# A change to a kernel

A Trainium2 kernel in raw Bass. Each change is traced through the code before it is run; then its result is given, and at the end why.

## The inputs

From the reference program:

~~~python
D_MODEL = 1024
BATCH = 1
SEQ = 128
DEPTH = 4
DEC_BATCH = 1
DEC_SEQ = 512
PAST_LEN = 128
GRID_W = 64
N_MIXERS = 3
N_HEADS = 16
N_KV_HEADS = 4
HEAD_DIM = D_MODEL // N_HEADS
Q_PER_KV = N_HEADS // N_KV_HEADS
QKV_DIM = (N_HEADS + 2 * N_KV_HEADS) * HEAD_DIM
WINDOW = 128
BLOCK = 128
ROPE_THETA = 10000.0
POOL_WINDOWS = (2, 4, 8, 16)
N_POOL_GROUPS = 4
POOL_GROUP_DIM = D_MODEL // N_POOL_GROUPS
N_FFT_GROUPS = 4
FFT_GROUP_DIM = D_MODEL // N_FFT_GROUPS
D_FF = ((8 * D_MODEL // 3 + 127) // 128) * 128
CONV_W = 3
EPS = 1e-6
NEG_INF = -1e30
N_ATTN_LAYERS = (DEPTH + 2) // 3
N_POOL_LAYERS = (DEPTH + 1) // 3
N_FFT_LAYERS = DEPTH // 3
kernel_name = 'hybrid_diffusion_prefix_trunk_step'
_drawn_inputs = setup_inputs
def setup_inputs(seed: int = 0) -> dict:
    key = jax.random.key(seed)
    ks = jax.random.split(key, 24)
    def nrm(k, shape, scale=1.0):
        return jax.random.normal(k, shape, jnp.float32) * scale
    cache_shape = (DEC_BATCH, N_ATTN_LAYERS, PAST_LEN, N_KV_HEADS, HEAD_DIM)
    return {
        'x_prompt': nrm(ks[0], (BATCH, SEQ, D_MODEL)),
        'x_sample': nrm(ks[1], (DEC_BATCH, DEC_SEQ, D_MODEL)),
        'cache_k': nrm(ks[2], cache_shape),
        'cache_v': nrm(ks[3], cache_shape),
        'c': nrm(ks[4], (DEC_BATCH, D_MODEL)),
        'c_ctx': nrm(ks[5], (D_MODEL,)),
        'norm_mix': 1.0 + nrm(ks[6], (DEPTH, D_MODEL), 0.1),
        'norm_ffn': 1.0 + nrm(ks[7], (DEPTH, D_MODEL), 0.1),
        'ada_w': nrm(ks[8], (DEPTH, D_MODEL, 6 * D_MODEL), 0.5 * D_MODEL ** -0.5),
        'ada_b': nrm(ks[9], (DEPTH, 6 * D_MODEL), 0.02),
        'attn_w_qkv': nrm(ks[10], (N_ATTN_LAYERS, D_MODEL, QKV_DIM), D_MODEL ** -0.5),
        'attn_q_norm': 1.0 + nrm(ks[11], (N_ATTN_LAYERS, HEAD_DIM), 0.1),
        'attn_k_norm': 1.0 + nrm(ks[12], (N_ATTN_LAYERS, HEAD_DIM), 0.1),
        'attn_sink': nrm(ks[13], (N_ATTN_LAYERS, N_HEADS)),
        'attn_w_o': nrm(ks[14], (N_ATTN_LAYERS, N_HEADS * HEAD_DIM, D_MODEL), (N_HEADS * HEAD_DIM) ** -0.5),
        'pool_w': nrm(ks[15], (N_POOL_LAYERS, N_POOL_GROUPS, POOL_GROUP_DIM, POOL_GROUP_DIM), POOL_GROUP_DIM ** -0.5),
        'pool_scale': 1.0 + nrm(ks[16], (N_POOL_LAYERS, D_MODEL), 0.1),
        'fnet_w': nrm(ks[17], (N_FFT_LAYERS, D_MODEL, D_MODEL), D_MODEL ** -0.5),
        'ffn_w_in': nrm(ks[18], (DEPTH, D_MODEL, 2 * D_FF), D_MODEL ** -0.5),
        'ffn_conv_w': nrm(ks[19], (DEPTH, CONV_W, 2 * D_FF), CONV_W ** -0.5),
        'ffn_conv_b': nrm(ks[20], (DEPTH, 2 * D_FF), 0.02),
        'ffn_w_out': nrm(ks[21], (DEPTH, D_FF, D_MODEL), D_FF ** -0.5),
    }
def setup_inputs(seed=0):
    import zlib
    import numpy as np
    out = dict(_drawn_inputs(seed))
    spreads = {}
    factors = {'cache_k': 3.174, 'attn_q_norm': 8.0, 'attn_sink': 8.0, 'ffn_conv_b': 5.079}
    for name, (base, spread) in spreads.items():
        noise = np.random.default_rng([zlib.crc32(name.encode()), seed]).standard_normal(out[name].shape)
        drawn = base * np.exp(spread * noise) if base else spread * noise
        out[name] = __import__('jax').numpy.asarray(drawn.astype(out[name].dtype))
    for name, factor in factors.items():
        out[name] = (out[name] * factor).astype(out[name].dtype)
    return out
~~~

## The kernel

This version passes the check below. Parts that the changes do not touch are left out, as marked.

~~~python
from contextlib import ExitStack
import numpy as np
import concourse.bass as bass
from concourse import mybir
F32 = mybir.dt.float32
F32R = mybir.dt.float32r
ALU = mybir.AluOpType
ACT = mybir.ActivationFunctionType
P = 128
D = 1024
KT = D // P
LAT, CTX = 512, 128
LAT0, CTX0 = 1, 514
NT = 644
NH = NT // 2
DEPTH = 4
KINDS = ("attn", "pool", "fnet", "attn")
HD = 64
# ... lines 19 to 22 left out
AW = 256
NCH = 6 * D // AW
CT = AW // P
# ... lines 26 to 34 left out
FIRST_CHUNKS = 2 * D // AW
# ... lines 36 to 52 left out
def build(nc, t):
    with ExitStack() as ctx:
        def sb(name, shape, dt=F32, stack=None):
            return (stack or ctx).enter_context(nc.sbuf_tensor(name, shape, dt))
        def sem(name):
            return ctx.enter_context(nc.semaphore(name))
        x = sb("x", [P, KT, NT])
        h_hi = sb("h_hi", [P, KT, NT], F32R)
        h_lo = sb("h_lo", [P, KT, NT], F32R)
# ... lines 62 to 65 left out
        ada_rows = sb("ada_rows", [P, AW])
# ... lines 67 to 102 left out
        with ExitStack() as a:
            qkv = sb("qkv", [P, 12, NT], F32, a)
# ... lines 105 to 111 left out
            prob = [[sb(f"prob{s}{hd}", [P, 512], F32, a) for hd in range(2)] for s in range(2)]
            probT = [[sb(f"probT{s}{hd}", [P, 512], F32, a) for hd in range(2)] for s in range(2)]
# ... lines 114 to 130 left out
        assert stage_store is not None and tmp_store is not None
        ps = ctx.enter_context(nc.psum_tensor("ps", [P, 8, 512], F32))
        INV_LAT, INV_CTX, ADA_ROWS, ADA_COLS = 4, 5, 6, 7
        SUMS = slice(256, 266)
        Q0, K0, V0 = 4, 2, 0
# ... lines 136 to 153 left out
        qkv_out = sem("qkv_out")
# ... lines 155 to 164 left out
        ada_row = sem("ada_row")
        ada_col = sem("ada_col")
        ada_done = sem("ada_done")
# ... lines 168 to 171 left out
        qk_ready = sem("qk_ready")
# ... lines 173 to 175 left out
        max_made = sem("max_made")
# ... lines 177 to 181 left out
        oh_made = sem("oh_made")
# ... lines 183 to 196 left out
        out_sent = sem("out_sent")
# ... lines 198 to 200 left out
        def sq_base(layer, second):
            return SQ0[layer] + (KT + (10 if KINDS[layer] == "attn" else 0) if second else 0)
        def low_base(layer, second):
            return KT * (2 * layer + second - (layer > 1 or (layer == 1 and second)))
        def rms_base(layer, second):
            return RMS0[layer] + (1 + (10 if KINDS[layer] == "attn" else 0) if second else 0)
# ... lines 207 to 212 left out
        def z_product(s):
            return ps[:].rearrange("p b n -> p (b n)")[:, (4 + 2 * s) * 512:(4 + 2 * s) * 512 + 5 * P]
        def product(s):
            return ps[:, 2 * s:2 * s + 2, 0:NH]
        units = []
        for layer, kind in enumerate(KINDS):
            if kind == "attn":
# ... lines 220 to 222 left out
            elif kind == "fnet":
# ... lines 224 to 228 left out
        CONSTS = ((cond, "cond"), (ada_bias, "ada_bias"), (gains, "gains"), (pool_scale, "pool_scale"),
                  (pick, "pick"), (two_heads, "two_heads"), (ident, "ident"), (conv, "conv"),
                  (head_gain, "head_gain"), (sink, "sink"))
        JOINED = ((LAT0, CTX0 - LAT0, 0), (CTX0, CTX, 1))
        PADS = ((0, LAT0), (LAT0 + LAT, 1), (CTX0 + CTX, NT - CTX0 - CTX))
        N_SETUP = 5 + 2 * len(PADS)
        STAGE_IN = (5, 5, 5, 10)
        TOKEN_BLOCKS = [LAT0 + P * n for n in range(LAT // P)] + [CTX0]
# ... lines 237 to 242 stand in the diff
            def load_unit(u, par, k, src):
                if not isinstance(u, int) or u >= 2:
                    sp.wait_ge(lo_made, u - 1)
                sp.dma_start(w_raw[par][:, 0:k, :], src).then_inc(raw_in[par], 16)
            def load_units(u0, n):
                for u in range(u0, u0 + n):
                    k, arr, row = units[u]
                    load_unit(u, u % 2, k, arr[row].rearrange("p (k c) -> p k c", k=k))
            def load_chunk(c, par, src):
                if not isinstance(c, int) or c >= 2:
                    sp.wait_ge(ada_mm, c - 1)
                sp.dma_start(ada_w[par][:], src).then_inc(ada_in[par], 16)
            def chunk_rows(c):
                return t["ada_w"][c].rearrange("p (k c) -> p k c", k=KT)
            def looped(arr, k, row):
                return arr[bass.ds(row, 1)].rearrange("a p (k c) -> p (a k) c", k=k)
            for dst, src in CONSTS:
                sp.dma_start(dst[:], t[src]).then_inc(const_in, 16)
            load_units(0, 2)
            for c in range(2):
                load_chunk(c, c, chunk_rows(c))
            sp.dma_start(x[:], t["x"]).then_inc(x_in, 16)
            for c in range(2, FIRST_CHUNKS):
                load_chunk(c, c % 2, chunk_rows(c))
            for layer, kind in enumerate(KINDS):
                u0 = UNIT0[layer]
                if layer and kind != "pool":
                    load_units(u0, 2)
                    sp.wait_ge(unit_done, u0)
                a = layer // 3
                if kind == "attn":
                    for dst, src in ((rope_cos[:], t["rope_cos"]), (rope_sin[:], t["rope_sin"]),
                                     (band[:], t["band"]), (ck[:], t["cache_k"][a]), (cv[:], t["cache_v"][a])):
                        sp.dma_start(dst, src).then_inc(stage_in, 16)
                elif kind == "fnet":
                    sp.dma_start(tab_raw[:, 0:6, :], t["dft"][4:10].rearrange("k p c -> p k c")).then_inc(tab_in[1], 16)
                    sp.dma_start(ctx_tab[:], t["dft_ctx"]).then_inc(ctx_tab_in, 16)
# ... lines 280 to 292 stand in the diff
                for half in range(2):
                    ub = u0 + MIX_UNITS[kind] + half * (2 * HALF + KT)
                    up_row = (2 * layer + half) * 2 * HALF
                    if half and layer + 1 < DEPTH and KINDS[layer + 1] == "fnet":
                        sp.wait_ge(pool_done, KT)
                        sp.dma_start(tab_raw[:, 6:10, :],
                                     t["dft"][0:4].rearrange("k p c -> p k c")).then_inc(tab_in[0], 16)
                    c0 = NCH * (layer + 1) + half * NCH // 2
                    with sp.Fori(0, HALF // 2) as i:
                        for n in range(4):
                            load_unit(i * 4 + (ub + n), n % 2, KT, looped(t["w_in"], KT, i * 4 + (up_row + n)))
                            if n % 2 and layer + 1 < DEPTH:
                                if kind == "pool":
                                    sp.wait_ge(pool_done, KT)
                                c = i * 2 + (c0 + n // 2)
                                load_chunk(c, n // 2, looped(t["ada_w"], KT, c))
                    load_units(ub + 2 * HALF - 2, 2)
                    if layer + 1 < DEPTH:
                        for c in range(c0 + HALF - 1, c0 + HALF + 1):
                            load_chunk(c, c % 2, chunk_rows(c))
                    with sp.Fori(0, KT // 2) as i:
# ... lines 314 to 316 left out
                    if half and layer + 1 < DEPTH and KINDS[layer + 1] == "pool":
                        sp.wait_ge(ada_mm, NCH * (layer + 2))
                        sp.dma_start(ada_w[0][:], t["w_pool"]).then_inc(w_pool_in, 16)
            for o in range(KT):
                wait_taken(sp, UNIT0[DEPTH] - KT + o)
                sp.dma_start(t["y"][:, o, :], x[:, o, :]).then_inc(out_sent, 16)
            sp.wait_ge(out_sent, 16 * (4 + KT))
        @block.gpsimd
        def _(pool):
# ... lines 326 to 333 left out
            for hx in (h_hi, h_lo):
# ... lines 335 to 345 left out
        def _(pe):
            def unit(u, par, k, rhs, ready=None, prior=None, middle=None):
                pe.wait_ge(lo_made, u + 1)
                if prior is None or not isinstance(prior, int) or prior > 0:
                    pe.wait_ge(taken[par], prior)
                for kk in range(k):
                    if middle and kk == k // 2:
                        middle()
                    if ready:
                        ready(kk)
                    b_hi, b_lo = rhs(kk)
                    for n, (w, b) in enumerate(((w_hi, b_hi), (w_hi, b_lo), (w_lo, b_hi))):
                        for hf in range(2):
                            mm = pe.matmul(ps[:, 2 * par + hf, 0:NH], w[par][:, kk, :],
                                           b[:, hf * NH:(hf + 1) * NH],
                                           start=(kk == 0 and n == 0), stop=(kk == k - 1 and n == 2))
                mm.then_inc(unit_done, 1)
            def h_tiles(kk):
                return h_hi[:, kk, :], h_lo[:, kk, :]
            def f_tiles(kk):
                return f_hi[:, kk, :], f_lo[:, kk, :]
            def unit_pair(u, layer, second):
                def tile(s, kk):
# ... lines 369 to 373 left out
                    for n, (w, b) in enumerate(((w_hi, h_hi), (w_hi, h_lo), (w_lo, h_hi))):
                        for hf in range(2):
                            mm = pe.matmul(ps[:, 2 * s + hf, 0:NH], w[s][:, kk, :],
                                           b[:, kk, hf * NH:(hf + 1) * NH],
                                           start=(kk == 0 and n == 0), stop=(kk == KT - 1 and n == 2))
                    if kk == KT - 1:
                        mm.then_inc(unit_done, 1)
# ... lines 381 to 390 left out
            def block_sums(src, sel, cols):
                for tb in range(5):
                    at = TOKEN_BLOCKS[tb]
                    c0 = SUMS.start + 2 * tb
                    mm = pe.matmul(ps[:, INV_CTX, c0:c0 + cols], src[:, at:at + P], sel, start=True, stop=True)
                return mm
            def turn_back(r):
                pe.wait_ge(inv_made, r + 1)
                for tb in range(5):
                    out = ps[:, INV_LAT, tb * P:(tb + 1) * P] if tb < 4 else ps[:, INV_CTX, 0:P]
                    mm = pe.transpose(out, inv_wide[:, tb, :], ident[:])
                mm.then_inc(inv_turned, 1)
            def sum_squares(layer, second):
# ... lines 404 to 407 left out
                if second and KINDS[layer] == "attn":
                    pe.wait_ge(ol_made, 40 * (layer // 3 + 1))
                block_sums(sq_sum, ones[:], 1).then_inc(sum_done, 1)
            def sum_heads(layer, i):
                a = layer // 3
                pe.wait_ge(sq_made, SQ0[layer] + KT + i + 1)
                pe.wait_ge(rstd_made, 2 * layer + 1)
                if i:
                    pe.wait_ge(qk_normed, 10 * a + i)
                block_sums(sq[i % 2], two_heads[:], 2).then_inc(heads_summed, 1)
            def turn_heads(layer, i):
                turn_back(RMS0[layer] + 1 + i)
            def ada_multiply(c, par, turn):
                pe.wait_ge(ada_in[par], turn * 16 + 16)
                if not isinstance(c, int) or c >= 1:
                    pe.wait_ge(ada_row, c)
                for r in range(2):
                    for j in range(4):
                        mm = pe.matmul(ps[32 * j:32 * j + 32, ADA_ROWS, 0:AW], cond_act[:, 4 * r + j, :],
                                       ada_w[par][:, 4 * r + j, :], start=(r == 0), stop=(r == 1),
                                       skip_group_check=True)
                mm.then_inc(ada_mm, 1)
            def ada_turn(c):
                pe.wait_ge(ada_row, c + 1)
                if not isinstance(c, int) or c >= 1:
                    pe.wait_ge(ada_done, c)
                for n in range(CT):
                    mm = pe.matmul(ps[:, ADA_COLS, 2 * n:2 * n + 2], ada_rows[:, n * P:(n + 1) * P], pick[:],
                                   start=True, stop=True)
                mm.then_inc(ada_col, 1)
            pe.wait_ge(const_in, 16 * len(CONSTS))
            pe.wait_ge(setup_done, N_SETUP)
            pe.wait_ge(cond_made, 1)
            for c in range(FIRST_CHUNKS):
                ada_multiply(c, c % 2, c // 2)
                if c:
                    ada_turn(c - 1)
# ... lines 445 to 473 stand in the diff
                            pe.wait_ge(v_ready, 2 * a + v)
                        for tb in range(5):
                            at = TOKEN_BLOCKS[tb]
                            mm = pe.transpose(ps[:, 6 + tb // 4, (tb % 4) * P:(tb % 4 + 1) * P],
                                              qkv[:, V0 + v, at:at + P], ident[:])
                        mm.then_inc(v_turned, 1)
                        if v == 0:
                            turn_heads(layer, 9)
                    pe.wait_ge(v_ready, 2 * (a + 1))
                    pe.wait_ge(stage_in, 16 * STAGE_IN[layer])
                    w0 = 40 * a
# ... lines 485 to 497 stand in the diff
                                           start=True, stop=True)
                            if nb < 4:
                                mm = pe.matmul(out[:, 384:512], q, ck[rows, ga, :], start=True, stop=True)
                            mm.then_inc(s_done, 1)
                    def turn(w):
                        nb, _ = WORK[w - w0]
                        for hd in range(2):
                            pe.wait_ge(p_ready, 2 * w + hd + 1)
                            if w == w0:
                                pe.wait_ge(qk_normed, 10 * (a + 1))
                            if w - w0 >= 1:
                                pe.wait_ge(pt_made, 2 * (w - 1) + hd + 1)
                            for b in BLOCKS[nb]:
                                mm = pe.transpose(ps[:, 4 + hd, b * P:(b + 1) * P],
                                                  prob[w % 2][hd][:, b * P:(b + 1) * P], ident[:])
                            mm.then_inc(t_done, 1)
                    def values(w):
                        nb, tile = WORK[w - w0]
                        ga = tile // 4
                        if w - w0 >= 2:
                            pe.wait_ge(ol_made, w - 1)
                        pe.wait_ge(pt_made, 2 * w + 2)
                        for b in BLOCKS[nb]:
# ... lines 521 to 527 stand in the diff
                    for w in range(w0, w0 + 42):
                        if w < w0 + 40:
                            scores(w)
                        if w - w0 >= 2:
# ... lines 532 to 544 stand in the diff
                        pe.wait_ge(w_pool_in, 16)
                        pe.wait_ge(hh_made, KT * 2 * layer + 2 * g + 2)
                        pe.wait_ge(rstd_made, 2 * layer + 1)
                        if n >= 2:
                            pe.wait_ge(z_made, n - 1)
                        for tb in range(5):
                            at = TOKEN_BLOCKS[tb]
                            for kk in range(2):
                                mm = pe.matmul(ps[:, 4 + 2 * par + tb // 4, (tb % 4) * P:(tb % 4 + 1) * P],
                                               h_whole[:, 2 * g + kk, at:at + P], ada_w[0][:, n, kk * P:(kk + 1) * P],
                                               start=(kk == 0), stop=(kk == 1))
                        mm.then_inc(z_done, 1)
                    def pooling(n):
# ... lines 558 to 560 left out
                        if n < 2:
                            wait_taken(pe, u0 - 2 + n)
                        else:
                            pe.wait_ge(pool_taken, n - 1)
                        for tb in range(5):
                            t0, t1 = POOL_SPAN[tb] if tb < 4 else (0, CTX)
                            mm = pe.matmul(ps[:, 2 * par + tb // 4, t0:t1], z[par][:, tb * P:(tb + 1) * P],
                                           pool_tab[:, g, POOL_AT[tb]:POOL_AT[tb] + t1 - t0],
                                           start=(tb in (0, 4)), stop=(tb in (3, 4)), skip_group_check=True)
                        mm.then_inc(pool_done, 1)
# ... lines 571 to 575 left out
                else:
                    pe.wait_ge(tabl_made, 2)
                    for g in range(4):
                        for tb in range(5):
# ... lines 580 to 590 left out
                            for kk in range(2):
                                for n, (hx, tab) in enumerate(((h_hi, tab_hi), (h_hi, tab_lo), (h_lo, tab_hi))):
                                    mm = pe.matmul(ps[:, 4 + tb % 4, :], hx[:, 2 * g + kk, at:at + P],
                                                   tab[:, kk, :], start=(kk == 0 and n == 0),
                                                   stop=(kk == 1 and n == 2))
                            mm.then_inc(ft_mm, 1)
# ... lines 597 to 600 left out
                        for c in range(2):
                            if g:
                                pe.wait_ge(ftl_made, 6 * (g - 1) + 4 + c + 1)
                            for tb in range(4):
                                for part in range(2):
                                    col = part * 256 + c * P
                                    for n, (ab, tab) in enumerate(((ab_hi, tab_hi), (ab_hi, tab_lo),
                                                                   (ab_lo, tab_hi))):
                                        pe.matmul(ps[:, 2 * c, :], ab[:, tb, col:col + P],
# ... lines 610 to 612 left out
                            for part in range(2):
                                col = part * 256 + c * P
                                mm = pe.matmul(ps[:, 2 * c + 1, 0:CTX], ab_ctx[:, col:col + P],
                                               ctx_tab[:, part * P:part * P + P], start=(part == 0),
                                               stop=(part == 1))
                            mm.then_inc(ft_mm, 1)
                    pe.wait_ge(ftl_made, 24)
                    for n in range(KT):
                        unit(u0 + n, n % 2, KT, h_tiles, None, (u0 + n) // 2)
                last = layer + 1 == DEPTH
                for half in range(2):
                    ub = u0 + MIX_UNITS[kind] + half * (2 * HALF + KT)
                    c0 = NCH * (layer + 1) + half * NCH // 2
# ... lines 626 to 628 left out
                    else:
                        unit(ub, 0, KT, h_tiles, None, ub // 2)
                        unit(ub + 1, 1, KT, h_tiles, None, ub // 2)
                    if not last:
                        ada_multiply(c0, 0, c0 // 2)
                    with pe.Fori(0, HALF // 2) as i:
                        for n in range(4):
                            u = ub + 2 + n
                            unit(i * 4 + u, n % 2, KT, h_tiles, None, i * 2 + u // 2)
                            if not last:
                                c = c0 + n // 2
                                if n % 2 == 0:
                                    ada_turn(i * 2 + c)
                                else:
                                    ada_multiply(i * 2 + (c + 1), (c + 1) % 2, i + (c + 1) // 2)
                    if not last:
                        ada_turn(c0 + HALF - 1)
                        ada_multiply(c0 + HALF, (c0 + HALF) % 2, (c0 + HALF) // 2)
                    def gated(kk):
                        pe.wait_ge(fl_made, fl0 + kk + 2)
                    unit(ub + 2 * HALF, 0, HALF, f_tiles, gated, (ub + 2 * HALF) // 2)
                    if not last:
                        ada_turn(c0 + HALF)
                    unit(ub + 2 * HALF + 1, 1, HALF, f_tiles, None, (ub + 2 * HALF) // 2)
                    with pe.Fori(0, KT // 2 - 1) as i:
                        for n in range(2):
                            u = i * 2 + (ub + 2 * HALF + 2 + n)
                            unit(u, n, HALF, f_tiles, None, i + (ub + 2 * HALF + 2) // 2)
        @block.scalar
        def _(act):
            def split_hi(u, par, k, turn):
# ... lines 660 to 662 left out
                act.activation(w_hi[par][:, 0:k, :], w_raw[par][:, 0:k, :], ACT.Copy).then_inc(hi_made, 1)
# ... lines 664 to 666 left out
            def square_free(layer, second, kk):
# ... lines 668 to 673 left out
                elif m:
                    act.wait_ge(sq_added, (KT - 1) * m)
                    if second and KINDS[layer] == "attn":
# ... lines 677 to 689 left out
            def root(i, done, used, scale, cols):
# ... lines 691 to 693 left out
                act.activation(rms[:, :, 0:cols],
                               ps[:, INV_CTX, SUMS].rearrange("p (b c) -> p b c", c=2)[:, :, 0:cols], ACT.Sqrt,
                               bias=eps[:, 0:1], scale=scale).then_inc(rms_made, 1)
            def gained(layer, second, tiles):
                m = 2 * layer + second
                shift = 24 if second else 0
                for kk in tiles:
                    if kk == 0:
                        act.wait_ge(gain_made, m + 1)
                        act.activation(h_hi[:, :, SH0:NT], mods[layer % 2][:, shift:shift + KT, :], ACT.Copy)
# ... lines 704 to 721 left out
            def high_tables(rows):
                for n in rows:
                    act.wait_ge(tab_in[0 if n < 4 else 1], 16)
                    act.activation(tab_hi[:, n, :], tab_raw[:, (n + 6) % 10, :], ACT.Copy).then_inc(tabh_made, 1)
# ... lines 726 to 732 left out
            for layer, kind in enumerate(KINDS):
                u0 = UNIT0[layer]
                norm(layer, False, 1 if layer and not explicit(layer, False) else 0)
                if kind == "attn":
                    a = layer // 3
                    for n in range(12):
                        i = n - K0
                        if i >= 1:
                            root(RMS0[layer] + i, heads_summed, 10 * a + i, 1.0 / HD, 2)
                        split_next(u0 + n)
                        wait_taken(act, u0 + n)
# ... lines 744 to 747 left out
                        for at, nn, cnd in JOINED:
# ... lines 749 to 753 left out
                            op = act.activation(qkv[:, n, at:at + nn], src, ACT.Identity, bias=bias)
                        op.then_inc(qkv_out, 1)
                    root(RMS0[layer] + 10, heads_summed, 10 * (a + 1), 1.0 / HD, 2)
                    w0 = 40 * a
                    def exps(w):
                        nb, tile = WORK[w - w0]
                        ga, r = tile // 4, tile % 4
                        lo, hi = KEYS[nb]
                        hi = 512 if nb < 4 else hi
                        for hd in range(2):
                            head = 8 * ga + 4 * hd + r
                            st = stat[:, w % 2, hd, :]
                            act.wait_ge(max_made, 2 * w + hd + 1)
                            act.activation(prob[w % 2][hd][:, lo:hi], prob[w % 2][hd][:, lo:hi], ACT.Exp,
                                           bias=st[:, 1:2], scale=HD ** -0.5, accum_out=st[:, 2:3])
                            act.activation(st[:, 3:4], sink[:, a, head:head + 1], ACT.Exp,
                                           bias=st[:, 1:2]).then_inc(exp_made, 1)
                    def turned(w):
                        nb, _ = WORK[w - w0]
                        b0, b1 = BLOCKS[nb][0] * P, (BLOCKS[nb][-1] + 1) * P
                        if w - w0 >= 2:
                            act.wait_ge(o_done, w - 1)
                        for hd in range(2):
                            act.wait_ge(t_done, 2 * w + hd + 1)
                            act.activation(probT[w % 2][hd][:, b0:b1], ps[:, 4 + hd, b0:b1],
                                           ACT.Copy).then_inc(pt_made, 1)
                    def out_hi(w):
# ... lines 781 to 787 stand in the diff
                        if w - w0 >= 2:
                            out_hi(w - 2)
                        if 1 <= w - w0 <= 40:
                            turned(w - 1)
                if kind == "pool":
                    shifted(layer, range(4))
                    for g in range(4):
                        for n in (2 * g, 2 * g + 1):
# ... lines 796 to 798 left out
                            act.activation(z[n % 2][:], z_product(n % 2), ACT.Copy).then_inc(z_made, 1)
# ... lines 800 to 804 left out
                if kind == "fnet":
# ... lines 806 to 808 left out
                    for g in range(4):
                        for tb in range(5):
                            act.wait_ge(ft_mm, 7 * g + tb + 1)
                            act.activation(ab_hi[:, tb, :] if tb < 4 else ab_ctx[:], ps[:, 4 + tb % 4, :],
                                           ACT.Copy).then_inc(fth_made, 1)
                        for c in range(2):
                            act.wait_ge(ft_mm, 7 * g + 5 + c + 1)
                            act.activation(h_hi[:, 2 * g + c, LAT0:LAT0 + LAT], ps[:, 2 * c, :], ACT.Copy)
                            act.activation(h_hi[:, 2 * g + c, CTX0:CTX0 + CTX], ps[:, 2 * c + 1, 0:CTX],
                                           ACT.Copy).then_inc(fth_made, 1)
                        if g < 2:
                            shifted(layer, (2 * g + 4, 2 * g + 5))
                if kind != "pool":
                    for n in range(KT):
                        if n == KT - 1:
                            act.wait_ge(unit_done, u0 + MIX_UNITS[kind])
                            gained(layer, True, (0,))
                        split_next(u0 + MIX_UNITS[kind] - KT + n)
# ... lines 827 to 847 left out
                for half in range(2):
                    ub = u0 + MIX_UNITS[kind] + half * (2 * HALF + KT)
# ... lines 850 to 883 left out
        def _(dve):
# ... lines 885 to 892 left out
            def ada_copy(c):
                dve.wait_ge(ada_mm, c + 1)
                if not isinstance(c, int) or c >= 1:
                    dve.wait_ge(ada_col, c)
                dve.tensor_copy(ada_rows[:], ps[:, ADA_ROWS, 0:AW]).then_inc(ada_row, 1)
            def ada_add(c, layer, tile):
                dve.wait_ge(ada_col, c + 1)
                cols = ps[:, ADA_COLS, 0:2 * CT].rearrange("p (n c) -> p n c", c=2)
                if isinstance(tile, int):
                    sl = slice(tile, tile + CT)
                    dve.tensor_tensor(mods[layer % 2][:, sl, :], cols, ada_bias[:, layer, sl, :],
                                      ALU.add).then_inc(ada_done, 1)
                else:
                    dve.tensor_tensor(mods[layer % 2][:, bass.ds(tile, CT), :], cols,
                                      ada_bias[:, layer, bass.ds(tile, CT), :], ALU.add).then_inc(ada_done, 1)
            def invert(r, cols):
# ... lines 909 to 911 left out
                dve.reciprocal(inv_rms[:, :, 0:cols], rms[:, :, 0:cols]).then_inc(inv_small, 1)
                dve.wait_ge(inv_small, r + 1)
                dve.tensor_copy(inv_wide[:].rearrange("p b (c n) -> p b c n", c=cols),
                                inv_rms[:, :, 0:cols].unsqueeze(3).broadcast_to((P, 5, cols, P // cols))
                                ).then_inc(inv_made, 1)
            def gain(layer, second):
                m = 2 * layer + second
                md = mods[layer % 2]
                dve.wait_ge(ada_done, NCH * (layer + 1) if m else FIRST_CHUNKS)
# ... lines 921 to 926 left out
            def gained_low(layer, second, tiles):
                m = 2 * layer + second
                shift = 24 if second else 0
                for kk in tiles:
                    dve.wait_ge(hh_made, KT * m + kk + 1)
                    if kk == 0:
                        dve.tensor_tensor(h_lo[:, :, SH0:NT], mods[layer % 2][:, shift:shift + KT, :],
                                          h_hi[:, :, SH0:NT].bitcast(F32), ALU.subtract)
                    for at, n, cnd in STREAMS:
                        op = dve.scalar_tensor_tensor(h_lo[:, kk, at:at + n], x[:, kk, at:at + n],
# ... lines 937 to 940 left out
            def norm(layer, second, first=0):
# ... lines 942 to 951 left out
                dve.tensor_copy(rstd[:, LAT0:LAT0 + LAT], ps[:, INV_LAT, :])
                dve.tensor_copy(rstd[:, CTX0:CTX0 + CTX], ps[:, INV_CTX, 0:CTX]).then_inc(rstd_made, 1)
                dve.wait_ge(rstd_made, m + 1)
            def normed_tiles(layer, tiles):
# ... lines 956 to 969 left out
                for kk in tiles:
                    dve.wait_ge(hh_made, base + kk + 1)
                    dve.wait_ge(xn_made, KT * (layer - 1) + kk + 1)
                    for at, n, cnd in STREAMS:
                        op = dve.scalar_tensor_tensor(h_lo[:, kk, at:at + n], xn[kk % 2][:, at:at + n],
# ... lines 975 to 981 left out
            def update(u, par, o, gate):
                dve.wait_ge(unit_done, u + 1)
                for at, n, bank, col, cnd in ((1, NH - 1, 0, 1, 0), (NH, LAT + 1 - NH, 1, 0, 0),
                                              (CTX0, CTX, 1, CTX0 - NH, 1)):
# ... lines 986 to 990 left out
                    op = dve.scalar_tensor_tensor(xt, ps[:, 2 * par + bank, col:col + n], gt, xt,
# ... lines 992 to 997 left out
            for c in range(FIRST_CHUNKS):
                ada_copy(c)
                if c:
                    ada_add(c - 1, 0, CT * (c - 1))
            ada_add(FIRST_CHUNKS - 1, 0, CT * (FIRST_CHUNKS - 1))
            for layer, kind in enumerate(KINDS):
                u0 = UNIT0[layer]
# ... lines 1005 to 1009 left out
                if kind == "fnet":
                    split_tables(range(4))
                norm(layer, False, 1 if layer and not explicit(layer, False) else 0)
                if kind in ("pool", "fnet"):
                    normed_tiles(layer, (0, 1))
                    normed_tiles(layer, (2, 3))
                if kind == "fnet":
                    split_tables(range(4, 10))
                gate = pool_gate if kind == "pool" else mods[layer % 2][:, 16:16 + KT, :]
                if kind == "attn":
# ... lines 1020 to 1022 left out
                    def rotate(i):
                        n = K0 + i
                        dve.wait_ge(inv_turned, r0 + i + 1)
                        dve.wait_ge(qkv_out, 12 * a + n + 1)
                        lat = qkv[:, n, LAT0:LAT0 + LAT]
                        which = 0 if n >= Q0 else 1
                        for tokens, inv in ((lat, ps[:, INV_LAT, :]),
                                            (qkv[:, n, CTX0:CTX0 + CTX], ps[:, INV_CTX, 0:CTX])):
# ... lines 1031 to 1033 left out
                        dve.wait_ge(qk_normed, 10 * a + i + 1)
                        own.link(dve.stream_shuffle(swapped[:], lat, [(p + 16) % 32 for p in range(32)]))
                        own.link(dve.tensor_tensor(swapped[:], swapped[:], rope_sin[:], ALU.mult))
                        own.link(dve.tensor_tensor(lat, lat, rope_cos[:], ALU.mult))
                        dve.tensor_tensor(lat, lat, swapped[:], ALU.add).then_inc(qk_ready, 1)
                    for n in range(12):
                        if n >= 2:
                            dve.wait_ge(qkv_out, 12 * a + n - 1)
                        if n >= 3:
# ... lines 1043 to 1056 stand in the diff
                        dve.tensor_copy(v_tok[:, 0:4, v * P:(v + 1) * P],
                                        ps[:, 6, :].rearrange("p (b c) -> p b c", b=4))
                        dve.tensor_copy(v_tok[:, 4, v * P:(v + 1) * P], ps[:, 7, 0:P]).then_inc(v_ready, 1)
                    rotate(9)
                    w0 = 40 * a
                    def masked(w):
                        nb, tile = WORK[w - w0]
                        ga, r = tile // 4, tile % 4
                        lo, hi = KEYS[nb]
                        hi = 512 if nb < 4 else hi
                        if w - w0 >= 2:
                            dve.wait_ge(t_done, 2 * (w - 1))
                        for hd in range(2):
# ... lines 1070 to 1076 stand in the diff
                            dve.tensor_scalar(st[:, 1:2], st[:, 0:1], -(HD ** -0.5), neg_sink[:, a, head:head + 1],
                                              ALU.mult, ALU.min).then_inc(max_made, 1)
                    def normed(w):
                        nb, _ = WORK[w - w0]
                        lo, hi = KEYS[nb]
                        hi = 512 if nb < 4 else hi
                        dve.wait_ge(exp_made, 2 * w + 2)
                        st = stat[:, w % 2, :, :]
                        own.link(dve.tensor_tensor(st[:, :, 4:5], st[:, :, 2:3], st[:, :, 3:4], ALU.add))
                        own.link(dve.reciprocal(st[:, :, 5:6], st[:, :, 4:5]))
                        for hd in range(2):
                            dve.tensor_scalar(prob[w % 2][hd][:, lo:hi], prob[w % 2][hd][:, lo:hi],
                                              st[:, hd, 5:6], None, ALU.mult).then_inc(p_ready, 1)
                    def out_lo(w):
# ... lines 1091 to 1097 stand in the diff
                            masked(w)
                        if 1 <= w - w0 <= 40:
# ... lines 1100 to 1105 stand in the diff
                        update(u0 + n, n % 2, n - 12, gate)
# ... lines 1107 to 1117 stand in the diff
                            for tb in range(4):
                                dve.wait_ge(fth_made, 7 * g + tb + 1)
                                dve.tensor_tensor(ab_lo[:, tb, :], ps[:, 4 + tb % 4, :],
                                                  ab_hi[:, tb, :].bitcast(F32), ALU.subtract).then_inc(ftl_made, 1)
                            for c in range(2):
                                dve.wait_ge(fth_made, 7 * g + 5 + c + 1)
                                for at, n, cnd in STREAMS:
                                    op = dve.tensor_tensor(h_lo[:, 2 * g + c, at:at + n],
                                                           ps[:, 2 * c + cnd, 0:n],
# ... lines 1127 to 1130 left out
                        for n in range(KT):
                            if n == KT - 1:
                                gain(layer, True)
                            update(u0 + n, n % 2, n, gate)
                            if n == KT - 1:
                                gained_low(layer, True, (0,))
                            split_next(u0 + n)
                    else:
                        for g in range(4):
                            if g < 2:
                                normed_tiles(layer, (2 * g + 4, 2 * g + 5))
                            for n in (2 * g, 2 * g + 1):
                                dve.wait_ge(pool_done, n + 1)
                                for at, m, cnd in STREAMS:
                                    op = dve.scalar_tensor_tensor(x[:, n, at:at + m], ps[:, 2 * (n % 2) + cnd, 0:m],
# ... lines 1146 to 1148 left out
                norm(layer, True, 0 if kind == "pool" else 1)
                gate = mods[layer % 2][:, 40:40 + KT, :]
                last = layer + 1 == DEPTH
                if kind == "attn":
                    dve.wait_ge(out_sent, 32 * (layer // 3 + 1))
                def up_step(u, par, v, pair, tile, k_next, c=None, c_tile=None, c_end=None, c_end_tile=None):
# ... lines 1155 to 1163 left out
                    if par == 0:
                        if c is not None:
                            ada_copy(c)
                    else:
# ... lines 1168 to 1178 left out
                        if c is not None:
                            ada_add(c, layer + 1, c_tile)
                        if c_end is not None:
                            ada_copy(c_end)
                for half in range(2):
                    ub = u0 + MIX_UNITS[kind] + half * (2 * HALF + KT)
                    v0 = (2 * layer + half) * 2 * HALF
                    ch = half * NCH // 2
                    c0 = NCH * (layer + 1) + ch
                    with dve.Fori(0, HALF // 2) as i:
                        own.enter(i, 6)
                        for n in range(4):
                            up_step(i * 4 + (ub + n), n % 2, i * 4 + (v0 + n), i * 2 + (v0 + n) // 2,
                                    i * 2 + n // 2, KT, None if last else i * 2 + (c0 + n // 2),
                                    i * (2 * CT) + CT * (ch + n // 2))
                    own.leave(HALF // 2)
                    for n in range(2 * HALF - 2, 2 * HALF):
                        c = c0 + HALF - 1
                        up_step(ub + n, n % 2, v0 + n, (v0 + n) // 2, n // 2, HALF, None if last else c,
                                CT * (ch + HALF - 1), None if last else c + 1)
                    ud = ub + 2 * HALF
                    for n in range(2):
                        update(ud + n, n, n, gate)
                        split_next(ud + n)
                        if n == 0 and not last:
                            ada_add(c0 + HALF, layer + 1, CT * (ch + HALF))
# ... lines 1205 to 1216 left out
def shape_constants():
# ... lines 1218 to 1220 left out
    d = p % HD
# ... lines 1222 to 1230 left out
    for g, w in enumerate(WINDOWS):
        for n, blocks in ((LAT, (0, 1, 3)), (CTX, (4,))):
# ... lines 1233 to 1235 left out
            for b in blocks:
                t0, t1 = POOL_SPAN[b] if b < 4 else (0, CTX)
# ... lines 1238 to 1256 left out
def lay_out(i):
# ... lines 1258 to 1278 left out
    cols = np.concatenate([np.arange(D + 256, D + 512), np.arange(D, D + 256), qcols])
# ... lines 1280 to 1321 left out
~~~

## The check

Each version is built for the chip and then run in the instruction-level simulator with its race detector on. The run must end, and the outputs must be finite and agree with the reference within bounds. A version can fail by a data race, a semaphore race, a deadlock, NaN or inf, wrong values, a read of memory that it has not written, or a refusal by the build. The simulator fills memory that was never written with NaN and refuses most reads of bytes that still belong to an earlier tile. The race detector takes semaphore waits and drains, with what follows from them, as order. Queue order serves between TensorE's matmuls and transposes, except in the row-tile case below; on another engine it does not order a compute instruction's write after an earlier compute instruction's read, whatever the distance. It also counts as data races, when nothing orders them, two engines on one PSUM bank and 32-partition quadrant, reads included; two matmuls from different row tiles of one tiling mode into one bank and quadrant; and two Pool instructions in which different Q7 cores both read or both write the same 16 partitions, the cores being counted from each operand's start partition. A wait on an engine's compute instruction covers its earlier compute instructions. Most reads of SBUF or PSUM bytes last written under another tensor's name are refused, padding included.

## Change 1, to the kernel above

~~~diff
--- before.py
+++ after.py
@@ -237,6 +237,9 @@
         KEYS = ((128, 384), (0, 384), (0, 384), (0, 256), (128, 256))
         BLOCKS = ((1, 2, 3), (0, 1, 2, 3), (0, 1, 2, 3), (0, 1, 3), (1,))
         WORK = [(nb, tile) for nb in range(5) for tile in range(KT)]
+        def chunk_of_work(layer, w):
+            c = FIRST_CHUNKS + (w - 1) // 2
+            return c if layer == 0 and w % 2 and c < NCH else None
         block = ctx.enter_context(nc.Block())
         @block.sync
         def _(sp):
@@ -280,13 +283,16 @@
                 for n in range(MIX_UNITS[kind]):
                     if n >= 2:
                         load_units(u0 + n, 1)
-                    if layer == 0 and FIRST_CHUNKS + n < NCH:
-                        load_chunk(FIRST_CHUNKS + n, n % 2, chunk_rows(FIRST_CHUNKS + n))
-                if kind == "attn":
-                    sp.wait_ge(qk_ready, 10 * (a + 1))
-                    sp.wait_ge(qkv_out, 12 * (a + 1))
-                    sp.dma_start(t["new_k"][a], qkv[:, K0:K0 + 2, CTX0:CTX0 + CTX]).then_inc(out_sent, 16)
-                    sp.dma_start(t["new_v"][a], qkv[:, V0:V0 + 2, CTX0:CTX0 + CTX]).then_inc(out_sent, 16)
+                    if layer == 0 and n in (2, 3):
+                        load_chunk(FIRST_CHUNKS + n - 2, n % 2, chunk_rows(FIRST_CHUNKS + n - 2))
+                    if kind == "attn" and n == 13:
+                        sp.wait_ge(qk_ready, 10 * (a + 1))
+                        sp.wait_ge(qkv_out, 12 * (a + 1))
+                        sp.dma_start(t["new_k"][a], qkv[:, K0:K0 + 2, CTX0:CTX0 + CTX]).then_inc(out_sent, 16)
+                        sp.dma_start(t["new_v"][a], qkv[:, V0:V0 + 2, CTX0:CTX0 + CTX]).then_inc(out_sent, 16)
+                        if layer == 0:
+                            for c in range(FIRST_CHUNKS + 2, NCH):
+                                load_chunk(c, c % 2, chunk_rows(c))
                 if layer + 1 < DEPTH and KINDS[layer + 1] == "pool":
                     sp.wait_ge(o_done, 40 * (a + 1))
                     sp.dma_start(pool_tab[:], t["pool_tab"]).then_inc(pool_in, 16)
@@ -445,29 +451,17 @@
             ada_turn(FIRST_CHUNKS - 1)
             for layer, kind in enumerate(KINDS):
                 u0 = UNIT0[layer]
-                def first_layers_chunk(n):
-                    c = FIRST_CHUNKS + n
-                    if layer == 0 and c < NCH:
-                        ada_multiply(c, c % 2, c // 2)
-                    if layer == 0 and n and c - 1 < NCH:
-                        ada_turn(c - 1)
                 if explicit(layer, False):
                     sum_squares(layer, False)
                     turn_back(rms_base(layer, False))
                 if kind == "attn":
                     a = layer // 3
                     unit_pair(u0, layer, False)
-                    first_layers_chunk(0)
-                    for n in range(1, 12):
-                        if n >= 2:
-                            unit(u0 + n, n % 2, KT, h_tiles, None, (u0 + n) // 2,
-                                 (lambda: sum_heads(layer, n - 3)) if n >= 3 else None)
-                        first_layers_chunk(n)
+                    for n in range(2, 12):
+                        unit(u0 + n, n % 2, KT, h_tiles, None, (u0 + n) // 2,
+                             (lambda: sum_heads(layer, n - 3)) if n >= 3 else None)
                         if n >= 3:
                             turn_heads(layer, n - 3)
-                    if layer == 0:
-                        ada_turn(FIRST_CHUNKS + 11)
-                        pe.wait_ge(ada_done, FIRST_CHUNKS + 12)
                     sum_heads(layer, 9)
                     for v in range(2):
                         if v or a:
@@ -485,13 +479,13 @@
                     def scores(w):
                         nb, tile = WORK[w - w0]
                         ga = tile // 4
-                        if w - w0 >= 2:
-                            pe.wait_ge(max_made, 2 * (w - 1))
+                        if w - w0 >= 1:
+                            pe.wait_ge(max_made, 2 * w)
                         pe.wait_ge(qk_ready, 10 * a + tile + 3)
                         for hd in range(2):
                             rows = slice(HD * hd, HD * hd + HD)
                             q = qkv[rows, Q0 + tile, TOKEN_BLOCKS[nb]:TOKEN_BLOCKS[nb] + P]
-                            out = ps[:, 2 * (w % 2) + hd, :]
+                            out = ps[:, hd, :]
                             lo, hi = KEYS[nb]
                             first = TOKEN_BLOCKS[nb] + lo - P
                             mm = pe.matmul(out[:, lo:hi], q, qkv[rows, K0 + ga, first:first + hi - lo],
@@ -521,7 +515,7 @@
                             for hd in range(2):
                                 kv = slice(HD * (2 * ga + hd), HD * (2 * ga + hd + 1))
                                 v = cv[:, kv] if b == 3 else v_tok[:, nb - 1 + b, kv]
-                                mm = pe.matmul(ps[HD * hd:HD * hd + HD, 6 + w % 2, 0:P], v,
+                                mm = pe.matmul(ps[HD * hd:HD * hd + HD, 2 + w % 2, 0:P], v,
                                                probT[w % 2][hd][:, b * P:(b + 1) * P],
                                                start=(b == BLOCKS[nb][0]), stop=(b == BLOCKS[nb][-1]))
                         mm.then_inc(o_done, 1)
@@ -532,13 +526,16 @@
                             values(w - 2)
                         if 1 <= w - w0 <= 40:
                             turn(w - 1)
+                        c = chunk_of_work(layer, w)
+                        if c is not None:
+                            ada_multiply(c, c % 2, c // 2)
+                            if c > FIRST_CHUNKS:
+                                ada_turn(c - 1)
+                    if layer == 0:
+                        ada_turn(NCH - 1)
                     pe.wait_ge(ol_made, 40 * (a + 1))
                     for n in range(12, 20):
                         unit(u0 + n, n % 2, KT, h_tiles, None, (u0 + n) // 2)
-                        if layer == 0 and FIRST_CHUNKS + n < NCH:
-                            ada_multiply(FIRST_CHUNKS + n, n % 2, (FIRST_CHUNKS + n) // 2)
-                        if layer == 0 and 12 < n <= NCH - FIRST_CHUNKS:
-                            ada_turn(FIRST_CHUNKS + n - 1)
                 elif kind == "pool":
                     def group_product(n):
                         par, g = n % 2, n // 2
@@ -781,7 +778,7 @@
                         nb, tile = WORK[w - w0]
                         act.wait_ge(o_done, w + 1)
                         act.activation(h_hi[:, tile, TOKEN_BLOCKS[nb]:TOKEN_BLOCKS[nb] + P],
-                                       ps[:, 6 + w % 2, 0:P], ACT.Copy).then_inc(oh_made, 1)
+                                       ps[:, 2 + w % 2, 0:P], ACT.Copy).then_inc(oh_made, 1)
                     for w in range(w0, w0 + 42):
                         if w < w0 + 40:
                             exps(w)
@@ -1043,14 +1040,8 @@
                             invert(r0 + n - 3, 2)
                         rescale(u0 + n, n % 2)
                         split_next(u0 + n)
-                        if layer == 0:
-                            ada_copy(FIRST_CHUNKS + n)
-                            if n:
-                                ada_add(FIRST_CHUNKS + n - 1, 0, CT * (FIRST_CHUNKS + n - 1))
                         if n >= 3:
                             rotate(n - 3)
-                    if layer == 0:
-                        ada_add(FIRST_CHUNKS + 11, 0, CT * (FIRST_CHUNKS + 11))
                     invert(r0 + 9, 2)
                     for v in range(2):
                         dve.wait_ge(v_turned, 2 * a + v + 1)
@@ -1070,7 +1061,7 @@
                             dve.wait_ge(s_done, 2 * w + hd + 1)
                             st = stat[:, w % 2, hd, :]
                             own.link(dve.tensor_tensor_reduce(
-                                out=prob[w % 2][hd][:, lo:hi], in0=ps[:, 2 * (w % 2) + hd, lo:hi],
+                                out=prob[w % 2][hd][:, lo:hi], in0=ps[:, hd, lo:hi],
                                 in1=band[:, lo:hi], scale=1.0, scalar=-3e38, op0=ALU.add, op1=ALU.max,
                                 accum_out=st[:, 0:1]))
                             head = 8 * ga + 4 * hd + r
@@ -1091,7 +1082,7 @@
                         nb, tile = WORK[w - w0]
                         cols = slice(TOKEN_BLOCKS[nb], TOKEN_BLOCKS[nb] + P)
                         dve.wait_ge(oh_made, w + 1)
-                        dve.tensor_tensor(h_lo[:, tile, cols], ps[:, 6 + w % 2, 0:P],
+                        dve.tensor_tensor(h_lo[:, tile, cols], ps[:, 2 + w % 2, 0:P],
                                           h_hi[:, tile, cols].bitcast(F32), ALU.subtract).then_inc(ol_made, 1)
                     for w in range(w0, w0 + 43):
                         if w < w0 + 40:
@@ -1100,6 +1091,13 @@
                             normed(w - 1)
                         if w - w0 >= 3:
                             out_lo(w - 3)
+                        c = chunk_of_work(layer, w - 1)
+                        if c is not None:
+                            ada_copy(c)
+                            if c > FIRST_CHUNKS:
+                                ada_add(c - 1, 0, CT * (c - 1))
+                    if layer == 0:
+                        ada_add(NCH - 1, 0, CT * (NCH - 1))
                     for n in range(12, 20):
                         if n == 19:
                             gain(layer, True)
@@ -1107,11 +1105,6 @@
                         if n == 19:
                             gained_low(layer, True, (0,))
                         split_next(u0 + n)
-                        c = FIRST_CHUNKS + n
-                        if layer == 0 and c < NCH:
-                            ada_copy(c)
-                        if layer == 0 and 12 < n <= NCH - FIRST_CHUNKS:
-                            ada_add(c - 1, 0, CT * (c - 1))
                 else:
                     if kind == "fnet":
                         for g in range(4):
~~~

### Trace

1. The hunks, in order.
- `chunk_of_work`: maps work index w to chunk `FIRST_CHUNKS + (w - 1) // 2` in layer 0, for w odd.
- SP: chunks 8, 9 load at n = 2, 3. At n = 13 come the `new_k`/`new_v` stores, then chunks 10..23 (`ada_w`, `ada_in`, `ada_mm`).
- PE: `first_layers_chunk` and the `ada_done` wait go from the qkv units.
- PE `scores`: banks 0/1 for every w, wait `max_made >= 2 * w`.
- PE `values`: banks 2/3 instead of 6/7.
- PE work loop: `ada_multiply`/`ada_turn` (banks 6/7); chunk code removed from units 12..19.
- ACT `out_hi`: bank 2 + w % 2.
- DVE: chunk code leaves the qkv loop; `masked` reads bank hd; `out_lo` reads bank 2 + w % 2; the work loop calls `chunk_of_work(layer, w - 1)`; chunk code leaves units 12..19.

2. Constants: AW = 256, NCH = 24, CT = 2, FIRST_CHUNKS = 8. There are 2816/128 = 22 feed-forward tiles, so HALF = 11, and HALF + 1 = 12 = NCH // 2 agrees with the SP loads. On PE, w = 1 gives chunk 8, w = 3 gives 9, w = 31 gives 23, and w = 33 gives 24, which is refused. All of 8..23 are covered once.

3. SP against PE: can the loads starve? `load_chunk(10)` waits `ada_mm >= 9`, met by `ada_multiply(8)` at w = 1. Chunk 23 waits `ada_mm >= 22`, met at w = 27. Before them SP needs `qk_ready` 10 and `qkv_out` 12, both produced before or around the start of the work loop without needing chunk 10. Units 14..19 load later, and PE reaches unit 12 only after the loop. No cycle.

4. Banks 0/1: `scores(w)` overwrites what `masked(w-1)` read; `masked` increments `max_made` twice per w, so `max_made >= 2 * w` covers both heads of w-1. At w = 0 the preceding `v_ready` wait follows the DVE's qkv reads. Closed.

5. Banks 2/3: `values(w)` waits `ol_made >= w - 1`, meaning `out_lo(w-2)` has read the same bank. `out_lo` itself waited `oh_made`, so the ACT read is covered too. ACT's copy waits `o_done`, and `out_lo` waits ACT. Unit 12 follows `ol_made >= 40 * (a + 1)`. The `turn` writes stay in banks 4/5. Closed.

6. Banks 6/7: the V transposes are read by DVE, then `pe.wait_ge(v_ready, 2 * (a + 1))` stands before the first `ada_multiply`. The removed `ada_done` wait protected chunk reads that no longer happen there. Closed.

7. DVE chunk indices. Iteration w = 0 calls `chunk_of_work(0, -1)`. In Python `-1 % 2` is 1 and `(-2) // 2` is -1, so c = 7, which is below NCH, and the function returns 7, not None. `ada_copy(7)` therefore runs a second time. Its waits (`ada_mm >= 8`, `ada_col >= 7`) are met. It copies bank 6, now holding V transposes, into `ada_rows` and raises `ada_row` from 8 to 9. `c > FIRST_CHUNKS` is false, so there is no add. Iteration w = 2 copies 8, w = 4 copies 9, w = 32 copies 23. After each `ada_copy(c)` with c >= 8, `ada_row` is c + 2 rather than c + 1.

8. Does the surplus harm the attention loop? At w = 1 PE runs `scores(1)`, `turn(0)`, `ada_multiply(8)`. `turn(0)` waits `p_ready >= 2`, made by `normed(0)` in DVE iteration 1, after the stray copy. So the stray read of bank 6 is ordered before the multiply. At w = 3, `ada_turn(8)` waits `ada_row >= 9`, already met by the stray copy. But `turn(2)` before it waits `p_ready >= 6`, from DVE iteration 3, while `ada_copy(8)` was in iteration 2. The same holds at w = 31: `turn(30)` waits on iteration 31, and `ada_copy(22)` was in 30. `ada_turn(23)` follows the loop, long after iteration 32. The stray rows are overwritten before any turn reads them. The error is masked here.

9. Is the count ever restored? Nothing clears `ada_row`. In the first half of layer 0's feed-forward, c0 = 24. `ada_row` enters at 25, where 24 is intended. PE `ada_turn(24)` waits `ada_row >= 25`, met without `ada_copy(24)`. It follows `unit(ub + 2)`, whose `lo_made` may or may not cover the copy; the head of `up_step` is left out, so this instance is not relied on.

10. The end of that half needs no unseen line. Last trip, i = 4, n = 3: PE runs `unit(ub + 21)`, then `ada_multiply(34)`. Directly after the loop comes `ada_turn(c0 + HALF - 1)`, that is `ada_turn(34)`, with waits `ada_row >= 35` and `ada_done >= 34`. `ada_copy(33)` already gives 35. The intended producer, `ada_copy(34)`, sits in `up_step(ub + 20)` and waits `ada_mm >= 35`, the completion of the multiply just issued. `ada_add(33)`, in the step for ub + 19, meets `ada_done` and precedes that copy. So no PE wait covers `ada_copy(34)`.

11. In the other direction, `ada_copy(34)` waits `ada_col >= 34`, which is `ada_turn(33)`, not turn 34. The PE read of `ada_rows` and the DVE write of it are unordered both ways. The turn normally reads chunk 33's rows, so layer 1's modulation would be wrong as well. `ada_multiply(35)` likewise waits `ada_row >= 35` and may write bank 6 while `ada_copy(34)` reads it. The Trainium skill's PSUM page ("PSUM — Partial Sum Buffer") says a PE write and a VectorE read of one bank and quadrant at once is a collision.

12. Remaining places: the later `ada_w[0]` load of `w_pool` waits `ada_mm`, whose count is right. Every count except `ada_row` is right. No wait becomes unreachable, since a surplus only releases earlier. The new operands have the old types and shapes, so the build has nothing new to refuse.

13. Weighing: the stray `ada_copy(7)` leaves `ada_row` one too high, harmless until layer 0's feed-forward. There the turn and the copy of the same chunk lose their order. The stale modulation values would reach the output later, so the unordered access is met first. A data race on `ada_rows` (or on bank 6 just after) is expected.

Verdict before the run: it fails with a data race (chance of passing: 4 in 100).

### Result

The version failed with a data race.

~~~text
RaceCondition: Single-core race (core 0)
READ(ada_rows) without proper synchronization with prior op WRITE(ada_rows) which is DVE instruction #681, but this READ is only synchronized with DVE instructions through #678.
Prior Instruction I-17123 : DVE TensorCopy wait:S[ada_col]>=R[DVE_tmp_17120] out=[dt.float32@ada_rows_set:[[256, 128], [1, 256]]] in=[dt.float32@ps_set+3072:[[4096, 128], [1, 256]]]  update:S[ada_row]++1
Current Instruction I-3892 :  PE Matmult wait:S[ada_done]>=R[PE_tmp_3889] out=[dt.float32@ps_set+3584:[[4096, 128], [1, 2]]] in=[dt.float32@pick_set:[[2, 128], [1, 2]], dt.float32@ada_rows_set:[[256, 128], [1, 128]]] start_tensor_calc=True stop_tensor_calc=True tile_size=(128, 128) tile_position=(0, 0) 
~~~

## Trying a fix

Step 7's extra `ada_copy(7)`, carried into the loop-end turn of steps 10 and 11, fits the message: PE I-3892 reads `ada_rows`, synchronized only through DVE #678, while I-17123, the copy raising `ada_row`, is #681. `chunk_of_work` must refuse chunks below `FIRST_CHUNKS`.

~~~diff
--- before.py
+++ after.py
@@ -240,5 +240,5 @@
         def chunk_of_work(layer, w):
             c = FIRST_CHUNKS + (w - 1) // 2
-            return c if layer == 0 and w % 2 and c < NCH else None
+            return c if layer == 0 and w % 2 and FIRST_CHUNKS <= c < NCH else None
         block = ctx.enter_context(nc.Block())
         @block.sync
~~~

For w = -1 the chunk is 7, now refused, so chunks 8 to 23 are copied once each and `ada_row` enters the feed-forward at 24. `ada_turn(34)` then needs `ada_copy(34)`. PE's own calls are unchanged, since w = 1 still gives 8. No deadlock appears: the copy of 8 at iteration 2 precedes the turn of 8 at w = 3. A second fault in the moved banks, hidden so far, remains the main risk, and a small one. Chance of passing: 91 in 100.

The patched version passed the check.

The run confirms that `FIRST_CHUNKS <= c < NCH` cures the fault; a chip run was not made. It adds no wait and gives up no part of the change. The cause's "loop-end turn" is false for the reported pair: `ada_turn(c0 + HALF - 1)` waits on constants, but both instructions shown wait on registers, so they likely sit in the feed-forward `Fori` loops. No other printed place needs the mend.

## Why change 1 failed

The deciding rule, from the code and the message: a wait orders only what its count proves. Before the change the chunk copies of layer 0's qkv loop started at `FIRST_CHUNKS + n` with n = 0, after chunks 0 to 7, with one increment per chunk, so `ada_row, c + 1` proved the copy of chunk c. A chip would be exposed too: the Trainium skill's overview page calls engines independent and unsynchronized access a real hazard, so a turn could take the previous chunk's rows (not run).

The trace in hindsight. The forecast was right. Step 7 decided it, and steps 8 to 11 carried the surplus to the missing order. Step 10's example is the peeled call with constant waits; the reported pair is likely an instance inside the loop, the kind that step 9 set aside because the head of `up_step` is left out. For that pair, the result shows that no wait on `lo_made` supplied the order. Step 2's HALF = 11 is inferred, since its line is left out, but the printed loop counts agree. The bank 6 collision in step 11 was not reported and stays untested; it would come from the same surplus, which the patched version lacks.

To carry over. When a helper maps a loop index to an optional work item and a caller passes an offset index, evaluate it at the first and last trips, negatives included, on every engine; then follow any extra semaphore increment past the loop to later waits on the absolute count.
